# A change to a kernel

A Trainium2 kernel in raw Bass. Each change is traced through the code before it is run; then its result is given, and at the end why.

## The inputs

From the reference program:

~~~python
D_MODEL = 1024
BATCH = 1
SEQ = 256
DEPTH = 2
LRU_WIDTH = 512
LRU_BLOCKS = 8
LRU_BLOCK = LRU_WIDTH // LRU_BLOCKS
LRU_C = 8.0
CONV_WIDTH = 4
RWKV_HEADS = 8
RWKV_HEAD = 64
RWKV_WIDTH = RWKV_HEADS * RWKV_HEAD
W_LORA = 64
A_LORA = 64
G_LORA = 128
LN_X_EPS = 1e-5 * RWKV_HEAD
MLSTM_HEADS = 8
MLSTM_HEAD = 128
MLSTM_WIDTH = MLSTM_HEADS * MLSTM_HEAD
MLSTM_CHUNK = 128
D_FF = 2816
N_EXPERTS = 8
TOP_K = 2
EXPERT_BLOCK = 256
RMS_EPS = 1e-6
EVEN_IN = 2 * LRU_WIDTH + 3 * RWKV_WIDTH + W_LORA + A_LORA + G_LORA
ODD_IN = 2 * MLSTM_WIDTH + 2 * MLSTM_HEADS
kernel_name = 'hybrid_rglru_rwkv7_mlstm_moe'
~~~

The reference program's inputs, by name, type and shape:

~~~text
x: float32 [1, 256, 1024]
l0_norm_mix: float32 [1024]
l0_w_in: float32 [1024, 2816]
l0_conv_w: float32 [4, 512]
l0_conv_b: float32 [512]
l0_gate_a_w: float32 [8, 64, 64]
l0_gate_a_b: float32 [512]
l0_gate_x_w: float32 [8, 64, 64]
l0_gate_x_b: float32 [512]
l0_lru_lambda: float32 [512]
l0_shift_mu: float32 [1792]
l0_w0: float32 [512]
l0_w_up: float32 [64, 512]
l0_a0: float32 [512]
l0_a_up: float32 [64, 512]
l0_g_up: float32 [128, 512]
l0_k_k: float32 [512]
l0_k_a: float32 [512]
l0_r_k: float32 [8, 64]
l0_ln_x_w: float32 [512]
l0_ln_x_b: float32 [512]
l0_w_out: float32 [1024, 1024]
l0_norm_ffn: float32 [1024]
l0_ffn_w1: float32 [1024, 2816]
l0_ffn_w3: float32 [1024, 2816]
l0_ffn_w2: float32 [2816, 1024]
l1_norm_mix: float32 [1024]
l1_w_in: float32 [1024, 2064]
l1_conv_w: float32 [4, 1024]
l1_conv_b: float32 [1024]
l1_wq: float32 [8, 128, 128]
l1_wk: float32 [8, 128, 128]
l1_wv: float32 [8, 128, 128]
l1_ig_b: float32 [8]
l1_fg_b: float32 [8]
l1_mh_norm_w: float32 [1024]
l1_w_out: float32 [1024, 1024]
l1_norm_ffn: float32 [1024]
l1_router: float32 [1024, 8]
l1_moe_w1: float32 [8, 1024, 2816]
l1_moe_w3: float32 [8, 1024, 2816]
l1_moe_w2: float32 [8, 2816, 1024]
final_norm: float32 [1024]
~~~

## The kernel

This version passes the check below. Parts that the changes do not touch are left out, as marked.

~~~python
from contextlib import ExitStack
import numpy as np
import concourse.bass as bass
from concourse import mybir
ALU = mybir.AluOpType
ACT = mybir.ActivationFunctionType
AX = mybir.AxisListType
F32 = mybir.dt.float32
I32 = mybir.dt.int32
U32 = mybir.dt.uint32
U8 = mybir.dt.uint8
P = 128
T = 256
D = 1024
KD = D // P
CH = T // P
# ... lines 17 to 21 left out
NPROD = 7
P1, P6, P5, P7, P4, P2, P3 = range(1, NPROD + 1)
E = 8
HD = 64
# ... lines 26 to 29 left out
SLOTS = 96
# ... lines 31 to 34 left out
STAGES = 2 * E
UNITS = STAGES * KD
PAIRED = E * NB
USLOTS = 10
# ... lines 39 to 42 left out
SMALL = (1, 4, 7)
SMALL_CAP = 64
ORDER = [7] + [SMALL.index(p) if p in SMALL else len(SMALL) + [q for q in range(1, E) if q not in SMALL].index(p) for p in range(1, E)]
# ... lines 46 to 52 left out
    VECS[_name] = NV
    NV += _n
# ... lines 55 to 65 stand in the diff
    c[:, IDENT:IDENT + P] = s == t
    c[:, BLK:BLK + P] = s // HD == t // HD
    c[:, ONES:ONES + P] = 1.0
    c[:, MEAN_D:MEAN_D + P] = 1.0 / D
    c[:, BLKM:BLKM + P] = (s // HD == t // HD) / HD
    c[:, SU:SU + P] = s < t
    c[:, FLOOR:FLOOR + P] = np.where(s <= t, 0.0, 1000.0)
    c[:, IOTA:IOTA + P] = t
# ... lines 74 to 77 left out
    c[:, SHORT:SHORT + E] = [32.0 * (p in SMALL) for p in range(E)]
    c[:, CAPS:CAPS + E] = [SMALL_CAP if p in SMALL else SLOTS for p in range(E)]
    c[:, MEANS + 8] = 1.0 / D
# ... lines 81 to 90 stand in the diff
    c[:, MASKS:MASKS + L] = s < t
    c[:, MASKS + L:MASKS + 2 * L] = s <= t
# ... lines 93 to 100 left out
def hybrid_rglru_rwkv7_mlstm_moe(nc, A, out):
    ctx = ExitStack()
    with ctx:
        def sb(name, shape, dt=F32):
            return ctx.enter_context(nc.sbuf_tensor(name, shape, dt))
        def sem(name):
            return ctx.enter_context(nc.semaphore(name))
        REG = RS * D
        W = sb("W", [P, 3 * REG + D])
# ... lines 110 to 114 left out
        S = sb("S", [P, SLOT9 + 8 * QN])
        cf = sb("cf", [P, NCONST])
        lm = sb("lm", [P, 2 * L], U8)
        vec = sb("vec", [P, NV])
        misc = sb("misc", [P, 96])
        rs = W[:, RC + RS * D:RC + RS * D + T]
        ps = ctx.enter_context(nc.psum_tensor("ps", [P, 8, 512], F32))
        def view(buf, start, pattern, /, **dims):
            n = 1
            for v in dims.values():
                n *= v
            return buf[:, start:start + n].rearrange(pattern, **dims)
        def col(name, j):
            return vec[:, VECS[name] + j:VECS[name] + j + 1]
        def con(at, rows=slice(0, P), n=P):
            return cf[rows, at:at + n]
        WIN_BLOCKS = [(20, 2), (12, 2), (14, 2), (8, 4), (0, 4), (16, 4), (4, 4)]
        win = []
        at = RA
# ... lines 134 to 142 left out
        at = 0
# ... lines 144 to 216 left out
        at = 0
# ... lines 218 to 231 left out
        row = S[0:8, at0:at0 + 10 * T].rearrange("p (n t) -> p n t", n=10)
# ... lines 233 to 236 left out
        at = 0
# ... lines 238 to 243 left out
        SG = view(S, take(E * T), "p (e t) -> p e t", e=E, t=T)
        OH = view(S, take(CH * E * SLOTS), "p (c e s) -> p c e s", c=CH, e=E, s=SLOTS)
        xtok = xn[:, :, :].rearrange("p (c k) t -> p c (k t)", c=CH)
        xsc = x[:, :, :].rearrange("p (c k) t -> p c (k t)", c=CH)
        xback = view(S, SLOT9, "p (c n) -> p c n", c=CH, n=D)
        rowsel = S[:, at - CH * E * SLOTS:at - CH * E * SLOTS + E * SLOTS].rearrange("p (b s) -> p b s", s=32)
        xmv = SG[:, :, :].rearrange("p (c e) t -> p c (e t)", c=CH)
        landed, turned = SG[:, 0:3, :].rearrange("p e t -> p (e t)"), SG[:, 3:6, :].rearrange("p e t -> p (e t)")
        UN = 2 * 4 * QN
        assert at <= PAIR6 + 2 * D <= PAIR4
        slots = [W[:, UN * i:UN * (i + 1)] for i in range(9)] + [S[:, SLOT9:SLOT9 + UN]]
        w13 = [slot.rearrange("p (w q n) -> p w q n", w=2, q=4, n=QN) for slot in slots]
        xg_over = view(W, UN * OVER_SLOTS, "p (e k s) -> p e k s", e=E, k=KD, s=SLOTS)
# ... lines 257 to 260 left out
        ye = W[:, at1:at1 + D]
        rt = W[:, at1 + D:at1 + D + 128].rearrange("p (n e) -> p n e", n=16)
        wrt = view(W, at1 + D - KD * 32, "p (k e) -> p k e", k=KD, e=32)
        parts = dmat[:, 0, 0:T]
# ... lines 265 to 276 stand in the diff
        gidx = sb("gidx", [P, 24], U32)
        chosen_expert = sb("chosen_expert", [1, E], I32)
        srt = hidT[:, :, :, :].rearrange("p b t n -> p (b t n)")
        old4, new4 = [srt[:, i:i + 32].rearrange("p (a e) -> p a e", a=4) for i in (0, 32)]
        key, rank, place = [srt[:, i:i + 8] for i in (64, 72, 80)]
# ... lines 282 to 291 stand in the diff
        in_wo0 = sem("in_wo0")
        in_u = [sem(f"in_u{i}") for i in range(9)] + [in_late]
        in_f13, in_f2 = in_u[0:3], in_u[3:7]
        U_BASE, D_BASE = [4, 4, 3, 1, 1, 1, 1, 0, 0, 3], 1
        in_xm, in_z, in_qkv, in_wo1, in_rt, in_wrt = sem("in_xm"), sem("in_z"), sem("in_qkv"), sem("in_wo1"), sem("in_rt"), sem("in_wrt")
        stored = sem("stored")
# ... lines 298 to 304 stand in the diff
        omm_done, lora_act, kk_sq, kk_sum, kk_root, kk_ready = [sem(n) for n in
            ("omm_done", "lora_act", "kk_sq", "kk_sum", "kk_root", "kk_ready")]
        z_done, sg_done, am_done, a_done, g_done, g_out, cum_done, e_done = [sem(n) for n in
            ("z_done", "sg_done", "am_done", "a_done", "g_done", "g_out", "cum_done", "e_done")]
        lam_exp, sp4_done, lgelu = sem("lam_exp"), sem("sp4_done"), sem("lgelu")
        conv0, lgate, lgate_out, lth, lroot, y_lru = [sem(n) for n in
            ("conv0", "lgate", "lgate_out", "lth", "lroot", "y_lru")]
        ops_done, tr_done, tr_out, pair_done, pair_out, xt_init, m_raw, low_done, scaled = [sem(n) for n in
            ("ops_done", "tr_done", "tr_out", "pair_done", "pair_out", "xt_init", "m_raw", "low_done", "scaled")]
        bonus_out = sem("bonus_out")
        zmm, zcp, xmm, xcp = sem("zmm"), sem("zcp"), sem("xmm"), sem("xcp")
        nv_done, nv_out, u_done, u_out, st_done, st_out, y_done, y_out = [sem(n) for n in
            ("nv_done", "nv_out", "u_done", "u_out", "st_done", "st_out", "y_done", "y_out")]
        ln_mm, ln_c, ln_sq, ln_root, bonus_mm, y_rw = [sem(n) for n in
            ("ln_mm", "ln_c", "ln_sq", "ln_root", "bonus_mm", "y_rw")]
        wo_done, res_done = sem("wo_done"), sem("res_done")
# ... lines 321 to 323 left out
        up_done, silu_done, hid_done, prod = [sem(n) for n in ("up_done", "silu_done", "hid_done", "prod")]
        xw_done, raw_out, tw_done = sem("xw_done"), sem("raw_out"), sem("tw_done")
# ... lines 326 to 332 left out
        gt_done, p1, rows_in, row_m, rows_done, gtr_done, gtok_out = [sem(n) for n in
            ("gt_done", "p1", "rows_in", "row_m", "rows_done", "gtr_done", "gtok_out")]
        xm_out, z_out, conv1, xc_done, qkv_done, qk_out, kv_out = [sem(n) for n in
            ("xm_out", "z_out", "conv1", "xc_done", "qkv_done", "qk_out", "kv_out")]
        kq_done, dlog_done, exp_done, sT_done, nd_done, nd_out = [sem(n) for n in
            ("kq_done", "dlog_done", "exp_done", "sT_done", "nd_done", "nd_out")]
        rden_done, rms_done, yt_done, ytr_done, y1_done = [sem(n) for n in
            ("rden_done", "rms_done", "yt_done", "ytr_done", "y1_done")]
        wrt_done, parts_out, ms_out = sem("wrt_done"), sem("parts_out"), sem("ms_out")
        lg_done, tk_done, tk_out, rt_exp_in, rt_exp, sel_done, pos_done, count_out, slots_done, flag_done = [sem(n) for n in
            ("lg_done", "tk_done", "tk_out", "rt_exp_in", "rt_exp", "sel_done", "pos_done", "count_out", "slots_done", "flag_done")]
        count_done = sem("count_done")
# ... lines 345 to 351 stand in the diff
        in_wf, WF0 = in_wo0, 16
# ... lines 353 to 359 stand in the diff
            s = unit_slot(n, u)
            before = U_BASE[s]
            for m in range(n):
                before += len([v for v in range(UNITS) if unit_slot(m, v) == s])
            return 16 * (before + u // (OVER_SLOTS if n else USLOTS) + 1)
        def pair_slot(n, v):
            return v % (OVER_PAIRS if n else DSLOTS)
        def pair_in(n, v):
            s = pair_slot(n, v)
            before = D_BASE
            for m in range(n):
# ... lines 371 to 377 stand in the diff
            return 0 if n == 0 else 4 * n - 3
        def tiles(n, g):
            return (0, 2) if n == 0 and g // 2 in SMALL else (0, 1, 2)
        def hids(n, g):
            return sum(len(tiles(m, i)) for m in range(n) for i in range(STAGES)) + sum(len(tiles(n, i)) for i in range(g))
        def yts(n):
# ... lines 384 to 391 stand in the diff
            if g in (0, STAGES - 1):
                return ()
# ... lines 394 to 400 stand in the diff
        block = ctx.enter_context(nc.Block())
        TURNS = [("project", i) for i in range(10)] + [("gate", i) for i in range(4)] + [("project", 10)]
# ... lines 403 to 408 left out
        def half(i):
            return slice(HD * i, HD * i + HD)
        def prods(q, i):
            return NPROD * (q - 1) + i
# ... lines 413 to 416 left out
        def _(sp):
# ... lines 418 to 422 left out
            for b, (j0, n) in enumerate(WIN_BLOCKS):
                if b:
                    sp.dma_start(win[b], w[:, :, j0 * P:(j0 + n) * P]).then_inc(in_win[b], 16)
                if b == 1:
                    sp.dma_start(cf[:, ONES:], A["cf"][:, ONES:]).then_inc(in_late, 16)
# ... lines 428 to 439 left out
            for p in range(3, NPAIR):
                if p == 3:
                    sp.wait_ge(up_done, 2)
                else:
                    sp.wait_ge(prod, prods(p - 3, NPROD))
                load13(p)
            sp.wait_ge(prod, prods(8, NPROD))
            load2(1)
            sp.wait_ge(prod, prods(9, NPROD))
            load2(2)
# ... lines 450 to 456 stand in the diff
            sp.wait_ge(prod, prods(NPAIR + 2, NPROD))
            sp.dma_start(wqkv, A["wqkv"].rearrange("p (a h n) -> p a h n", a=3, h=8)).then_inc(in_qkv, 16)
            sp.wait_ge(prod, prods(NPAIR + 3, NPROD))
# ... lines 460 to 475 left out
            def load_u(n, u):
                p, i = divmod(u, 2 * KD)
                src = chosen_rows(u13, p, i, 2 * KD) if p else u13[u]
                sp.dma_start(w13[unit_slot(n, u)], src.rearrange("p (w q n) -> p w q n", w=2, q=4)).then_inc(in_u[unit_slot(n, u)], 16)
# ... lines 480 to 483 left out
            def refill_unit(n, u):
                ahead = OVER_SLOTS if n else USLOTS
                if u + ahead < UNITS:
                    sp.wait_ge(m_u, UNITS * n + u + 1)
# ... lines 488 to 496 left out
            def first_refills():
                for g in range(STAGES):
                    for k in range(KD):
                        refill_unit(0, g * KD + k)
                        if g * KD + k == KD + 2:
                            sp.wait_ge(ix_done, IX0 + 1)
# ... lines 503 to 508 left out
                sp.wait_ge(m_u, LAST + 1)
# ... lines 510 to 547 left out
            with sp.If(over != 0):
                sp.wait_ge(in_wf, WF0 + 16)
                for n in range(1, PASSES):
                    read_experts()
                    sp.wait_ge(m_u, UNITS * n)
                    for i in range(OVER_SLOTS):
                        load_u(n, i)
                    sp.wait_ge(m_d, NB * E * n)
                    for v in range(OVER_PAIRS):
# ... lines 557 to 565 stand in the diff
            for c, i in ((0, 0), (0, 1), (1, 0), (1, 1)):
                sp.wait_ge(xn_done, 3 * KD + 4 + 2 * c + i + 1)
                sp.dma_start(out[c * P:(c + 1) * P, 512 * i:512 * (i + 1)], xtok[:, c, 512 * i:512 * (i + 1)]).then_inc(stored, 16)
# ... lines 569 to 579 stand in the diff
            nc.gpsimd.tensor_copy(XX[:, :, :, :, :].rearrange("p q x j t -> p (q x j) t"),
                                  con(EYE, n=L).unsqueeze(1).broadcast_to([P, 32, L])).then_inc(xt_init, 1)
# ... lines 582 to 585 left out
                                        DSC.rearrange("p j c -> p (j c)").unsqueeze(2).broadcast_to([P, 4 * NC, L]), ALU.mult).then_inc(scaled, 1)
            pool.wait_ge(m_raw, 2)
# ... lines 588 to 600 stand in the diff
            def gather(e):
                if e > 1:
                    pool.wait_ge(xg_done, XG0 + e - 1)
# ... lines 604 to 631 stand in the diff
                return nc.tensor.matmul(o, l, r, start=start, stop=stop, **kw)
            def summed_mean(i, bank, squares):
# ... lines 634 to 636 left out
            def drained(turn):
                kind, i = TURNS[turn]
                if kind == "gate":
                    pe.wait_ge(lgate_out, i + 1)
                elif i in SHIFTED:
# ... lines 642 to 665 left out
            def pair(i):
                c2, kind = divmod(i, 3)
# ... lines 668 to 857 left out
            for i in range(2):
                pe.wait_ge(y_rw, i + 1)
# ... lines 860 to 868 left out
            def product(q, r, first, weights, moving):
# ... lines 870 to 874 left out
                ins.then_inc(prod, 1)
# ... lines 876 to 905 left out
            def down_pair(d):
# ... lines 907 to 916 left out
                ins.then_inc(prod, 1)
# ... lines 918 to 1075 left out
            def gather(n, i):
                e0, e1 = GATHERS[i]
                pe.wait_ge(oh_done, 2 * n + (1 if i == 0 else 2))
                if n:
                    pe.wait_ge(xs_done, XS0 + 2 * CH)
                o, w = (e1 - e0) * SLOTS, KD * n * len(GATHERS)
                for k in range(KD):
                    if i == 0:
                        bank, at = k // 2, (k % 2) * o
                    else:
                        bank, at = 6 + k % 2, 0
                        if k >= 2:
                            pe.wait_ge(m_xg, xgs(n) + 4 + 8 * (i - 1) + k - 1)
                        elif i == 2:
                            pe.wait_ge(m_xg, xgs(n) + 12)
                        else:
                            pe.wait_ge(sg_out, sgs(n) + 3 + k)
                    for c in range(CH):
                        rows = xsc[:, c, :].rearrange("p (m k) -> p k m", k=KD)[:, k, :] if i else xsc[:, c, k * P:(k + 1) * P]
                        ins = mm(ps[:, bank, at:at + o], rows,
                                 OH[:, c, e0:e1, :].rearrange("p e s -> p (e s)"), c == 0, c == 1)
                    if i or k % 2:
                        ins.then_inc(m_gather, 1)
            def slot_rows():
                pe.wait_ge(oh_done, 2)
                for bank, b0, b1 in ((6, 0, 512), (7, 512, E * SLOTS)):
                    for c in range(CH):
                        ins = mm(ps[:, bank, 0:b1 - b0], con(ONES), OH[:, c, :, :].rearrange("p e s -> p (e s)")[:, b0:b1], c == 0, c == 1)
                ins.then_inc(rr_done, 1)
            def scatter_matrices(n):
# ... lines 1106 to 1111 left out
                for i in range(4):
                    if i >= 2:
                        pe.wait_ge(sg_out, sgs(n) + i - 1)
                    for u in range(2):
                        for c in range(CH):
# ... lines 1117 to 1122 stand in the diff
                        pe.wait_ge(m_yout, E)
                    for i in range(2):
                        h = half(i)
                        mm(ps[:, 2 * c + i, :], SG[h, E - 2, c * P:(c + 1) * P], ye[h, 0:512], True, True).then_inc(m_sc, 1)
                    return
                if e == E - 1:
                    pe.wait_ge(m_add, adds(n, e))
                elif c == 0:
                    pe.wait_ge(m_yout, yts(n) + e + 1)
                pe.wait_ge(m_hid, hids(n, min(2 * e + 3, STAGES - 1)) + 1 + c)
                for i in range(2):
                    if e == E - 1 and c == 0:
                        pe.wait_ge(m_yout, yts(n) + e + i + 1)
                        pe.wait_ge(y_half, YH0 + 2 * n + i - 1)
                    ins = mm(ps[:, 2 * c + i, :], SG[:, e, c * P:(c + 1) * P], ye[:, 512 * i:512 * (i + 1)], True, True)
                    if i or e == E - 1:
                        ins.then_inc(m_sc, 1)
            def up(n, g):
                e = g // 2
                if g >= 4 and g % 2 == 0 and n:
                    pe.wait_ge(m_add, adds(n, e - 1))
# ... lines 1144 to 1150 left out
                for k in range(KD):
                    u = g * KD + k
                    pe.wait_ge(in_u[unit_slot(n, u)], unit_in(n, u))
# ... lines 1154 to 1156 left out
                    for t in tiles(n, g):
                        if k == 0 and (n or g):
                            pe.wait_ge(m_hid, hids(*before) + (tiles(*before).index(t) + 1 if t in tiles(*before) else 0))
                        for w in range(2):
                            for q in range(4):
                                ins = mm(ps[32 * q:32 * q + 32, 2 * t + w, 0:QN], rows[:, k, 32 * t:32 * t + 32],
                                         w13[unit_slot(n, u)][:, w, q, :], k == 0, k == KD - 1)
# ... lines 1164 to 1169 stand in the diff
                if p == 0:
# ... lines 1171 to 1176 stand in the diff
                if p == 5:
                    pe.wait_ge(m_ht, hids(n, 2 * e + 2))
# ... lines 1179 to 1181 left out
                for turn in range(2 if n == 0 and e in SMALL else 3):
                    if turn == 2 and n == 0 and e < E - 1:
                        for u in range(2):
                            h, b = divmod(2 * p + u, NB)
                            for g in range(4):
                                ins = mm(ps[32 * g:32 * g + 32, 7, 0:T], hidT[:, h, 1, 32 * b:32 * b + 32], w2p[:, u, T * g:T * (g + 1)],
                                         p == 0 and u == 0, p == NB - 1 and u == 1, skip_group_check=True)
                        continue
                    for g in range(4):
                        i, odd = divmod(g, 2)
                        u, t = (odd, 1) if turn == 2 else (turn, 2 * odd)
                        h, b = divmod(2 * p + u, NB)
                        ins = mm(ps[32 * g:32 * g + 32, 6 + turn // 2, :], hidT[:, h, t, 32 * b:32 * b + 32],
                                 w2p[:, u, 512 * i:512 * (i + 1)], p == 0 and turn != 1, p == NB - 1 and turn != 0,
                                 skip_group_check=True)
# ... lines 1197 to 1235 left out
            with pe.If(over != 0):
                for n in range(1, PASSES):
                    pe.wait_ge(m_add, adds(n, 0))
                    experts(n)
        @block.scalar
        def _(act):
            n = [0]
            def step(ins):
                n[0] += 1
                ins.then_inc(act_seq, 1)
                act.wait_ge(act_seq, n[0])
            A_ = nc.scalar.activation
            act.dma_start(vec[:, :], A["vecs"]).then_inc(in_con, 16)
            act.dma_start(cf[:, 0:ONES], A["cf"][:, 0:ONES]).then_inc(in_con, 16)
# ... lines 1250 to 1274 left out
            A_(mix[0:HD, 12, :], mix[0:HD, 12, :], ACT.Tanh).then_inc(lora_act, 1)
# ... lines 1276 to 1348 left out
            for c in range(NC):
                c2, u = divmod(c, 2)
                act.wait_ge(nv_done, c + 1)
                A_(RHS[half(u), c2, 0].rearrange("p j v -> p (j v)"), ps[half(u), 0, c2 * T:(c2 + 1) * T], ACT.Copy).then_inc(nv_out, 1)
                act.wait_ge(u_done, 2 * c + 1)
                A_(U[half(u), c2, 0].rearrange("p j v -> p (j v)"), ps[half(u), 2, c2 * T:(c2 + 1) * T], ACT.Copy).then_inc(u_out, 1)
# ... lines 1355 to 1367 left out
            for p in range(1, NPAIR):
                act.wait_ge(prod, prods(p, P1))
                A_(u1, ps[:, region(p, 0), 0:T], ACT.Copy).then_inc(u1_out, 1)
                act.wait_ge(prod, prods(p, P2))
# ... lines 1372 to 1375 left out
            for d in range(ND):
                act.wait_ge(prod, prods(NPAIR + d, P1))
# ... lines 1378 to 1428 left out
            def tokens_out(i):
                for c in range(CH):
                    act.wait_ge(tk_done, 2 * i + c + 1)
                    A_(xtok[:, c, 512 * i:512 * (i + 1)], ps[:, 4 + 2 * i + c, :], ACT.Copy).then_inc(tk_out, 1)
# ... lines 1433 to 1458 left out
                    A_(sil[:, i % 2, :], ps[:, 2 * t, 0:QN], ACT.Silu).then_inc(m_silu, 1)
            def expert_out(n, e):
# ... lines 1461 to 1467 stand in the diff
                        A_(ye[:, 0:512], ps[:, 6, :], ACT.Copy)
                        A_(ye[:, 512:768], ps[:, 7, 0:T], ACT.Copy).then_inc(m_yout, 1)
                    return
                act.wait_ge(m_sc, adds(n, e))
                for i in range(2):
                    for b2 in range(1 if e == E - 1 else 2):
                        ins = A_(ye[64 * b2:64 * b2 + 64, 512 * i:512 * (i + 1)], ps[64 * i:64 * i + 64, 6 + b2, :], ACT.Copy)
                    if i or e == E - 1:
                        ins.then_inc(m_yout, 1)
# ... lines 1477 to 1502 left out
            with act.If(over != 0):
                for turn in range(1, PASSES):
                    expert_out(turn - 1, E - 1)
                    if turn == 1:
                        act.wait_ge(in_xr, XR0 + 32)
# ... lines 1508 to 1512 left out
                act.wait_ge(m_sc, adds(PASSES, 0))
            A_(misc[:, 86:87], con(EPS, n=1), ACT.Sqrt)
            expert_out(0, E - 1)
            for c, i in ((0, 0), (0, 1), (1, 0), (1, 1)):
                act.wait_ge(xn_done, 3 * KD + 2 * c + i + 1)
                A_(junk[:, 2 * c + i, :], xtok[:, c, 512 * i:512 * (i + 1)], ACT.Square, accum_out=fsum[:, 2 * c + i:2 * c + i + 1]).then_inc(sq_done, 1)
# ... lines 1519 to 1522 left out
        def _(dve):
            V = nc.vector
            n = {}
            def step(ins, s=dve_seq):
                n[s.name] = n.get(s.name, 0) + 1
                ins.then_inc(s, 1)
                dve.wait_ge(s, n[s.name])
# ... lines 1530 to 1580 left out
            V.tensor_scalar(misc[:, 24:28], SP4, -2.0, None, ALU.mult).then_inc(sp4_done, 1)
# ... lines 1582 to 1625 left out
            def pair(i):
                c2, kind = divmod(i, 3)
# ... lines 1628 to 1689 left out
            for c in range(NC):
                c2, u = divmod(c, 2)
                dve.wait_ge(nv_done, c + 1)
                V.tensor_copy(RHS[half(u), c2, 1].rearrange("p j v -> p (j v)"), ps[half(u), 1, c2 * T:(c2 + 1) * T]).then_inc(nv_out, 1)
# ... lines 1694 to 1696 left out
                V.tensor_copy(U[half(u), c2, 1].rearrange("p j v -> p (j v)"), ps[half(u), 3, c2 * T:(c2 + 1) * T]).then_inc(u_out, 1)
# ... lines 1698 to 1712 left out
            for i in range(2):
# ... lines 1714 to 1720 left out
                V.tensor_tensor(xn[:, 4 + 2 * i:6 + 2 * i, :], y1f[:, j0, :], gate_rw[:, j0, :], ALU.mult).then_inc(y_rw, 1)
# ... lines 1722 to 1789 left out
            for p in range(1, NPAIR):
# ... lines 1791 to 1794 left out
                dve.wait_ge(prod, prods(p, P6))
# ... lines 1796 to 1798 left out
                dve.wait_ge(prod, prods(p, P7))
# ... lines 1800 to 1805 left out
                dve.wait_ge(prod, prods(p, P4))
                V.tensor_tensor(both[2], pair_of(u3), pair_of(r[3]), ALU.add)
                dve.wait_ge(prod, prods(p, P3))
# ... lines 1809 to 1818 left out
            for d in range(ND):
# ... lines 1820 to 1827 left out
                dve.wait_ge(prod, prods(q, P6))
# ... lines 1829 to 1834 left out
                dve.wait_ge(prod, prods(q, P7))
# ... lines 1836 to 1842 left out
                dve.wait_ge(prod, prods(q, P4))
# ... lines 1844 to 1846 left out
                dve.wait_ge(prod, prods(q, P2))
                V.tensor_tensor(x11, x11, r[0], ALU.add).then_inc(res_done, 1)
                scaled_tile(2 * d)
                dve.wait_ge(prod, prods(q, P3))
# ... lines 1851 to 1948 left out
            iota8 = cf[:, IOTA:IOTA + 8]
# ... lines 1950 to 1968 left out
            def gather_matrices(es, scaled):
                for e in es:
                    for c in range(CH):
                        if scaled:
                            ins = V.tensor_scalar(OH[:, c, e, :], con(IOTA, n=SLOTS), rt[:, 14 + c, e:e + 1], rt[:, 6, 4 + c:5 + c], ALU.is_equal, ALU.mult)
                        else:
                            ins = V.tensor_scalar(OH[:, c, e, :], con(IOTA, n=SLOTS), rt[:, 14 + c, e:e + 1], None, ALU.is_equal)
                ins.then_inc(oh_done, 1)
# ... lines 1977 to 1983 stand in the diff
                    for c in range(CH):
                        ins = V.tensor_scalar(OHg[:, e, c, :], con(order), rt[:, 14 + c, e:e + 1], rt[:, 8 + c, e:e + 1], ALU.is_equal, ALU.mult)
# ... lines 1986 to 1990 left out
            V.tensor_copy(old4[:, 3, :], iota8)
            dve.wait_ge(count_done, 1)
            step(V.tensor_copy(old4[:, 2, :], ps[:, 4, 0:8]), count_out)
            step(V.scalar_tensor_tensor(key, old4[:, 2, :], float(E), con(FIRST_KEY, n=E), ALU.mult, ALU.add))
            step(V.tensor_tensor(less, across(key), key.unsqueeze(2).broadcast_to([P, E, E]), ALU.is_lt))
            step(V.reduce_sum(rank, less, AX.X))
            step(V.tensor_tensor(perm, across(rank), con(RANKS, n=E).unsqueeze(2).broadcast_to([P, E, E]), ALU.is_equal))
# ... lines 1998 to 2006 left out
            step(V.tensor_scalar(rt[:, 6, 3:4], rt[:, 6, 2:3], 0.0, None, ALU.is_gt))
            V.tensor_copy(flag[0:1, 0:1], rt[0:1, 6, 3:4]).then_inc(flag_done, 1)
            step(V.tensor_scalar(old4[:, 0:2, :], new4[:, 0:2, :], 31.5, None, ALU.is_gt))
            step(V.tensor_tensor(old4[:, 0:2, :], old4[:, 0:2, :], con(SHORT, n=E).unsqueeze(1).broadcast_to([P, CH, E]), ALU.mult))
            step(V.tensor_tensor(rt[:, 14:16, :], new4[:, 0:2, :], old4[:, 0:2, :], ALU.add))
            for c in range(CH):
                for k in range(2):
                    ins = V.tensor_scalar(chosen[:, c, k, :], iota8, rt[:, 4 + c, k:k + 1], None, ALU.is_equal)
# ... lines 2015 to 2026 stand in the diff
            step(V.tensor_scalar(rt[:, 7, 0:2], rt[:, 6, 0:2], 1.0, None, ALU.add))
            step(V.reciprocal(rt[:, 7, 0:2], rt[:, 7, 0:2]))
            step(V.tensor_tensor(rt[:, 7, 2:4], rt[:, 7, 0:2], rt[:, 6, 0:2], ALU.mult))
            for c in range(CH):
                V.tensor_scalar(rt[:, 8 + c, :], iota8, rt[:, 4 + c, 0:1], rt[:, 7, c:c + 1], ALU.is_equal, ALU.mult)
                ins = V.tensor_scalar(rt[:, 10 + c, :], iota8, rt[:, 4 + c, 1:2], rt[:, 7, 2 + c:3 + c], ALU.is_equal, ALU.mult)
# ... lines 2033 to 2038 left out
            def slots():
                dve.wait_ge(rr_done, RR0 + 1)
                V.tensor_tensor(rowsel[:, 0:16, :], ps[:, 6, :].rearrange("p (b s) -> p b s", s=32),
                                con(PICK, n=32).unsqueeze(1).broadcast_to([P, 16, 32]), ALU.mult)
# ... lines 2043 to 2071 stand in the diff
                                          vec[:, w0:w0 + KD].unsqueeze(2).broadcast_to([P, KD, 32]), ALU.mult)
                ins.then_inc(xg_done, 1)
            def add(n, e, c):
                dve.wait_ge(m_sc, adds(n, e) + c + 1)
                V.tensor_tensor(xtok[:, c, :], xtok[:, c, :], ps[:, 2 * c:2 * c + 2, :].rearrange("p b n -> p (b n)"), ALU.add).then_inc(m_add, 1)
            def add_half(first, c, i, done):
                dve.wait_ge(m_sc, first + 2 * c + i + 1)
                return V.tensor_tensor(xtok[:, c, 512 * i:512 * (i + 1)], xtok[:, c, 512 * i:512 * (i + 1)], ps[:, 2 * c + i, :], ALU.add).then_inc(done, 1)
            def last_out(n):
                dve.wait_ge(m_d, NB * E * (n + 1))
                for i in range(2):
                    V.tensor_copy(ye[64:128, 512 * i:512 * (i + 1)], ps[64 * i:64 * i + 64, 7, :]).then_inc(y_half, 1)
# ... lines 2084 to 2098 left out
            def experts(n):
                hidden(n, 0)
                if n == 0:
                    slots()
                if n == 0:
                    gathered(1)
                hidden(n, 1)
                if n == 0:
# ... lines 2107 to 2125 stand in the diff
                for c, i in ((0, 0), (0, 1), (1, 0), (1, 1)):
                    add_half(adds(n, E - 1), c, i, m_add)
                dve.wait_ge(m_add, adds(n + 1, 0))
# ... lines 2129 to 2131 left out
            with dve.If(over != 0):
                dve.wait_ge(xs_done, XS0 + CH)
                for turn in range(1, PASSES):
                    added(turn - 1)
                    V.tensor_scalar(rt[:, 14:16, :], rt[:, 14:16, :], -float(SLOTS), None, ALU.add).then_inc(pos_shifted, 1)
# ... lines 2137 to 2141 left out
                dve.wait_ge(m_sc, adds(PASSES, 0))
                dve.wait_ge(in_wf, WF0 + 32)
            def scaled(c, i):
                o = slice(512 * i, 512 * (i + 1))
                V.scalar_tensor_tensor(xtok[:, c, o], xtok[:, c, o], frec[:, c:c + 1], wrow[:, o], ALU.mult, ALU.mult).then_inc(xn_done, 1)
# ... lines 2147 to 2170 left out
    for name, at in VECS.items():
# ... lines 2172 to 2220 left out
~~~

## The check

Each version is built for the chip and then run in the instruction-level simulator with its race detector on. The run must end, and the outputs must be finite and agree with the reference within bounds. A version can fail by a data race, a semaphore race, a deadlock, NaN or inf, wrong values, a read of memory that it has not written, or a refusal by the build. The simulator fills memory that was never written with NaN and refuses most reads of bytes that still belong to an earlier tile.

## Change 1, to the kernel above

~~~diff
--- before.py
+++ after.py
@@ -55,11 +55,10 @@
 EPS, MEAN_D, ONES, BLK, IDENT, BLKM, SU, FLOOR, IOTA, ROWS = [2 * (i > 0) + P * (i - (i > 0)) for i in range(10)]
 MASKS, LOW, EYE = ROWS + P, ROWS + 2 * P, ROWS + 2 * P + (LV - 1) * L
 MEANS, PICK = EYE + L, EYE + L + 32
-TOK, QUARTER, SIDE, EVEN, ODD, SPARE6, SPARE7 = [PICK + 32 + i for i in (0, 2, 3, 4, 5, 6, 7)]
+TOK, QUARTER, EVEN, ODD = [PICK + 32 + i for i in (0, 2, 4, 5)]
 RANKS, FIRST_KEY, SHORT, CAPS = [PICK + 40 + E * i for i in range(4)]
 ROWS_LAST = PICK + 40 + 4 * E
 NCONST = ROWS_LAST + P
-YROWS = 2 * T + 1
 def constants():
     s, t = np.arange(P)[:, None], np.arange(P)[None, :]
     c = np.zeros((P, NCONST), np.float32)
@@ -81,10 +80,8 @@
     c[:, PICK:PICK + 32] = s % 32 == np.arange(32)[None, :]
     p = np.arange(P)
     c[:, TOK], c[:, TOK + 1] = p + 1, p + 1 + P
-    c[:, QUARTER], c[:, SIDE] = p // 32, p // 64
+    c[:, QUARTER] = p // 32 - 4
     c[:, EVEN], c[:, ODD] = (p // 32) % 2 == 0, (p // 32) % 2 == 1
-    c[:, SPARE6] = 8 * T
-    c[:, SPARE7] = 16 * T
     c[:, EPS] = 1e-6
     c[:, EPS + 1] = 1e-5 * HD
     s, t = s % L, np.arange(L)[None, :]
@@ -265,12 +262,12 @@
         assert at1 + D + 128 <= 3 * REG + D
         LAST = UNITS - KD
         wrow = slots[LAST % USLOTS][:, 0:D]
-        yback = [slots[(LAST - 2 + a) % USLOTS][:, D * c:D * (c + 1)] for a in range(2) for c in range(CH)]
+        slot_sel = view(cf, MASKS, "p (s t) -> p s t", s=2, t=T)
+        token_of = (rt[:, 0:2, :], rt[:, 12:14, :])
         fsum, ftot, frec = misc[:, 88:92], misc[:, 92:94], misc[:, 94:96]
         junk = hidT[:, :, :, :].rearrange("p b t n -> p (b t n)")[:, 0:2048].rearrange("p (c n) -> p c n", c=4)
         vrow, tok4 = misc[:, 0:24], misc[:, 24:48]
-        v6, t6, t7 = misc[:, 48:56], misc[:, 56:64], misc[:, 64:72]
-        zero = S[:, 11584:11584 + D]
+        v6 = misc[:, 48:56]
         gb = sb("gb", [8, 2])
         idx = sb("idx", [P, CH, 8], U32)
         flag = sb("flag", [1, 1], I32)
@@ -282,10 +279,8 @@
         less, perm = [srt[:, i:i + 64].rearrange("p (a e) -> p a e", a=8) for i in (96, 160)]
         moved = srt[:, 256:512].rearrange("p (a b e) -> p a b e", a=4, b=8)
         chosen = srt[:, 512:544].rearrange("p (c k e) -> p c k e", c=CH, k=2)
-        sidx = idx
-        y_rows = nc.dram_tensor("y_rows", (YROWS, D), F32, kind="Internal").ap()
         m_rows = nc.dram_tensor("m_rows", (8, T), F32, kind="Internal").ap()
-        x_rows = nc.dram_tensor("x_rows", (T + 1, D), F32, kind="Internal").ap()
+        x_rows = nc.dram_tensor("x_rows", (T, D), F32, kind="Internal").ap()
         in_x, in_con, in_late = sem("in_x"), sem("in_con"), sem("in_late")
         in_d = [sem(f"in_d{i}") for i in range(7)] + [in_x]
         in_win = in_d[0:7]
@@ -298,7 +293,7 @@
         in_x2, in_win2, in_small0 = in_xm, in_z, in_wo1
         in_m, IM0 = in_con, 32
         in_xr, XR0 = in_xm, 32
-        dve_seq, act_seq, pool_seq = sem("dve_seq"), sem("act_seq"), sem("pool_seq")
+        dve_seq, act_seq = sem("dve_seq"), sem("act_seq")
         sq_done, mean_done, root_done, xn_done = sem("sq_done"), sem("mean_done"), sem("root_done"), sem("xn_done")
         zeroed, sum_done = sem("zeroed"), sem("sum_done")
         proj, part, mixed, lgact = sem("proj"), sem("part"), sem("mixed"), sem("lgact")
@@ -345,7 +340,7 @@
         oh_done, ohg_done, sgt_done, sg_out = [sem(n) for n in ("oh_done", "ohg_done", "sgt_done", "sg_out")]
         m_u, m_silu, m_hid, m_ht, m_d, m_yout, m_sc, m_add, m_gather, m_xg = [sem(n) for n in
             ("m_u", "m_silu", "m_hid", "m_ht", "m_d", "m_yout", "m_sc", "m_add", "m_gather", "m_xg")]
-        pool_io, g_in, y_sent = sem("pool_io"), sem("g_in"), sem("y_sent")
+        pool_io, g_in, sel_made = sem("pool_io"), sem("g_in"), sem("sel_made")
         pos_shifted, PS0 = flag_done, 1
         xs_done, XS0 = lam_exp, 1
         y_half, YH0 = xt_init, 1
@@ -353,7 +348,7 @@
         rr_done, RR0 = z_done, 1
         ix_done, IX0 = sp4_done, 1
         xg_done, XG0 = omm_done, 3
-        ADDS = 4
+        ADDS = 4 * E
         def unit_slot(n, u):
             return u % (OVER_SLOTS if n else USLOTS)
         def unit_in(n, u):
@@ -371,7 +366,7 @@
                 before += len([i for i in range(PAIRED) if pair_slot(m, i) == s])
             return 16 * (before + v // (OVER_PAIRS if n else DSLOTS) + 1)
         def adds(n, e):
-            return 0 if n == 0 else ADDS + (2 * E + 2) * (n - 1) + 2 * e
+            return 4 * e if n == 0 else ADDS + (2 * E + 2) * (n - 1) + 2 * e
         def xgs(n):
             return 0 if n == 0 else 20 * n - 16
         def sgs(n):
@@ -384,8 +379,6 @@
             return 0 if n == 0 else (E + 1) * n - 1
         def gins(e):
             return sum(16 * len(tiles(0, 2 * i)) for i in range(1, e + 1))
-        def sents(e):
-            return sum(16 if i in SMALL else 32 for i in range(e))
         SQ = {"mix0": 0, "ffn0": 1, "mix1": 2, "ffn1": 3, "final": 4}
         def pairs_behind(g, k):
             e, turns = (g - 1) // 2, {}
@@ -394,7 +387,7 @@
             if g == 1:
                 turns = {3: (0,), 5: (1,), 6: (2,), 7: (3, 4)}
             elif g % 2:
-                turns = {1: (0,), 3: (1,), 5: (2,), 7: (3, 4)}
+                turns = {2: (0,), 4: (1,), 5: (2,), 7: (3, 4)}
             else:
                 turns = {1: (5,), 2: (6,), 4: (7,), 5: (8,), 7: (9, 10)}
             return [(e, p) for p in turns.get(k, ())]
@@ -450,7 +443,6 @@
             w = A["l1_w_in"].rearrange("(k p) n -> p k n", p=P)
             sp.wait_ge(prod, prods(NPAIR, NPROD))
             sp.dma_start(wxm, w[:, :, 0:D]).then_inc(in_xm, 16)
-            sp.wait_ge(pool_io, 16 * 5)
             sp.dma_start(wgt, A["wgt"].rearrange("p (k n) -> p k n", k=KD)).then_inc(in_rt, 16)
             sp.wait_ge(prod, prods(NPAIR + 1, NPROD))
             load2(3)
@@ -557,9 +549,9 @@
                         load_d(n, v)
                     if n == 1:
                         sp.wait_ge(m_add, adds(1, 0))
-                        sp.wait_ge(pool_io, 16 * 11)
+                        sp.wait_ge(pool_io, 16 * CH)
                         for c in range(CH):
-                            sp.dma_start(xback[:, c, :], x_rows[1 + P * c:1 + P * (c + 1), :]).then_inc(in_xr, 16)
+                            sp.dma_start(xback[:, c, :], x_rows[P * c:P * (c + 1), :]).then_inc(in_xr, 16)
                     refills(n)
                 sp.wait_ge(m_u, UNITS * PASSES)
                 sp.dma_start(wrow, A["wf"].broadcast_to([P, D])).then_inc(in_wf, 16)
@@ -569,11 +561,6 @@
             sp.wait_ge(stored, 16 * 4)
         @block.gpsimd
         def _(pool):
-            n = [0]
-            def step(ins):
-                n[0] += 1
-                ins.then_inc(pool_seq, 1)
-                pool.wait_ge(pool_seq, n[0])
             nc.gpsimd.memset(lxp[:, :, 0:3], 0.0).then_inc(zeroed, 1)
             pool.wait_ge(in_late, 48)
             pool.wait_ge(proj, 1)
@@ -588,13 +575,6 @@
             for lv in range(2, LV):
                 nc.gpsimd.tensor_tensor(ML[:, lv - 1].rearrange("p q j t -> p (q j) t"), M[:, :, :, :].rearrange("p q j t -> p (q j) t"),
                                         con(LOW + (lv - 1) * L, n=L).unsqueeze(1).broadcast_to([P, 16, L]), ALU.mult).then_inc(low_done, 1)
-            pool.wait_ge(y_rw, 2)
-            pool.wait_ge(prod, prods(2, NPROD))
-            step(nc.gpsimd.memset(zero, 0.0))
-            pool.dma_start(x_rows[0:1, :], zero[0:1, :]).then_inc(pool_io, 16)
-            for i in range(2 * CH):
-                pool.dma_start(y_rows[1 + P * i:1 + P * (i + 1), :], zero).then_inc(pool_io, 16)
-            pool.wait_ge(pool_io, 16 * 5)
             pool.wait_ge(res_done, 16)
             nc.gpsimd.memset(xmp[:, :, 0:3], 0.0).then_inc(zeroed, 1)
             nc.gpsimd.memset(vx[:, :, :, P:P + 1], 1.0).then_inc(zeroed, 1)
@@ -604,28 +584,13 @@
                 for b in tiles(0, 2 * e):
                     nc.gpsimd.indirect_dma_start(landed[:, T * b:T * (b + 1)], None, x_rows.rearrange("r (i n) -> (r i) n", i=4),
                                                  bass.IndirectOffsetOnAxis(ap=gidx[:, 3 * e + b:3 * e + b + 1], axis=0),
-                                                 bounds_check=4 * (T + 1) - 1, oob_is_err=False).then_inc(g_in, 16)
+                                                 bounds_check=4 * T - 1, oob_is_err=False).then_inc(g_in, 16)
             pool.wait_ge(xs_done, XS0 + CH)
             for c in range(CH):
-                pool.dma_start(x_rows[1 + P * c:1 + P * (c + 1), :], xmv[:, c, :]).then_inc(pool_io, 16)
-            pool.wait_ge(pool_io, 16 * 7)
+                pool.dma_start(x_rows[P * c:P * (c + 1), :], xmv[:, c, :]).then_inc(pool_io, 16)
             pool.wait_ge(ix_done, IX0 + 1)
-            for e in range(1, 3):
+            for e in range(1, E):
                 gather(e)
-            for e in range(E - 1):
-                pool.wait_ge(m_yout, e + 1)
-                nc.gpsimd.indirect_dma_start(y_rows.rearrange("r (h n) -> (r h) n", h=2), bass.IndirectOffsetOnAxis(ap=sidx[:, 0, e:e + 1], axis=0),
-                                             ye[:, 0:512], None, bounds_check=2 * YROWS - 1, oob_is_err=False).then_inc(y_sent, 16)
-                if e not in SMALL:
-                    nc.gpsimd.indirect_dma_start(y_rows.rearrange("r (h n) -> (r h) n", h=4), bass.IndirectOffsetOnAxis(ap=sidx[:, 1, e:e + 1], axis=0),
-                                                 ye[:, 512:768], None, bounds_check=4 * YROWS - 1, oob_is_err=False).then_inc(y_sent, 16)
-                if e + 3 < E:
-                    gather(e + 3)
-            pool.wait_ge(y_sent, sents(E - 1))
-            pool.wait_ge(in_u[unit_slot(0, UNITS - 1)], unit_in(0, UNITS - 1))
-            for a in range(2):
-                for c in range(CH):
-                    pool.dma_start(yback[2 * a + c], y_rows[1 + T * a + P * c:1 + T * a + P * (c + 1), :]).then_inc(pool_io, 16)
         @block.tensor
         def _(pe):
             def mm(o, l, r, start, stop, **kw):
@@ -1117,6 +1082,24 @@
                             ins = nc.tensor.transpose(ps[:, 6 + i % 2, u * T + c * P:u * T + (c + 1) * P], OHg[:, 2 * i + u, c, :], con(IDENT))
                     ins.then_inc(sgt_done, 1)
             def scatter(n, e, c):
+                if n == 0 and e < E - 1:
+                    if c == 0:
+                        pe.wait_ge(m_yout, e + 1)
+                        pe.wait_ge(sel_made, e + 1)
+                    else:
+                        pe.wait_ge(m_add, adds(0, e) + 2)
+                    t = slice(c * P, (c + 1) * P)
+                    for i in range(2):
+                        ins = mm(ps[:, 6 + i, :], slot_sel[half(i), 0, t], ye[half(i), 0:512], True, e in SMALL, skip_group_check=True)
+                        if e in SMALL:
+                            ins.then_inc(m_sc, 1)
+                    for odd in range(2) if e not in SMALL else ():
+                        for i in range(2):
+                            g = slice(HD * i + 32 * odd, HD * i + 32 * odd + 32)
+                            ins = mm(ps[:, 6 + i, T * odd:T * odd + T], slot_sel[g, 1, t], ye[g, 512:768], False, odd == 1, skip_group_check=True)
+                            if odd:
+                                ins.then_inc(m_sc, 1)
+                    return
                 if n == 0:
                     if c == 0:
                         pe.wait_ge(m_hid, hids(0, STAGES))
@@ -1164,6 +1147,8 @@
                     ins.then_inc(m_u, 1)
                     if n == 0 and g == 0 and k < 2:
                         gather_first(k + 2)
+                    if n == 0 and g % 2 and g >= 3 and k < CH:
+                        scatter(0, (g - 3) // 2, k)
                     for e2, p in pairs_behind(g, k) if n == 0 else ():
                         down(0, e2, p)
             def down(n, e, p):
@@ -1171,6 +1156,8 @@
                     pe.wait_ge(m_ht, hids(n, 2 * e + 1))
                     if n or e:
                         pe.wait_ge(m_yout, yts(n) + e)
+                    if n == 0 and e:
+                        pe.wait_ge(m_add, adds(0, e))
                     if n == 0 and e == 0:
                         pe.wait_ge(ix_done, IX0 + 1)
                         pe.wait_ge(sg_out, 1)
@@ -1461,7 +1448,7 @@
                 act.wait_ge(m_d, NB * (E * n + e + 1))
                 if n == 0:
                     if e:
-                        act.wait_ge(y_sent, sents(e))
+                        act.wait_ge(m_sc, adds(0, e))
                     if e in SMALL:
                         A_(ye[:, 0:512], ps[:, 6, :], ACT.Copy).then_inc(m_yout, 1)
                     else:
@@ -1977,7 +1964,7 @@
             def row_matrices(es):
                 for e in es:
                     for c in range(CH):
-                        ins = V.tensor_scalar(OH[:, c, e, :], con(IOTA, n=SLOTS), rt[:, 14 + c, e:e + 1], rt[:, c, e:e + 1], ALU.is_equal, ALU.mult)
+                        ins = V.tensor_scalar(OH[:, c, e, :], con(IOTA, n=SLOTS), rt[:, 14 + c, e:e + 1], con(TOK + c, n=1), ALU.is_equal, ALU.mult)
                 return ins
             def scatter_rows(es, order):
                 for e in es:
@@ -2015,12 +2002,6 @@
             step(ins)
             step(V.tensor_tensor(chosen, chosen, place.unsqueeze(1).unsqueeze(1).broadcast_to([P, CH, 2, E]), ALU.mult))
             step(V.reduce_sum(rt[:, 4:6, 0:2], chosen, AX.X))
-            for c in range(CH):
-                ins = V.tensor_scalar(rt[:, c, :], iota8, rt[:, 4 + c, 1:2], float(T), ALU.is_equal, ALU.mult)
-            step(ins)
-            for c in range(CH):
-                ins = V.tensor_scalar(rt[:, c, :], rt[:, c, :], con(TOK + c, n=1), None, ALU.add)
-            step(ins)
             step(V.tensor_tensor(rt[:, 6, 0:2], rt[:, 2:4, 1], rt[:, 2:4, 0], ALU.subtract))
             step(V.tensor_tensor(rt[:, 6, 0:2], rt[:, 6, 0:2], rt[:, 6, 4:6], ALU.mult), rt_exp_in)
             dve.wait_ge(rt_exp, 1)
@@ -2043,29 +2024,35 @@
                 step(V.tensor_tensor(rowsel[:, 16:24, :], ps[:, 7, 0:T].rearrange("p (b s) -> p b s", s=32),
                                      con(PICK, n=32).unsqueeze(1).broadcast_to([P, 8, 32]), ALU.mult))
                 step(V.reduce_sum(vrow, rowsel, AX.X))
-                step(V.tensor_scalar(tok4, vrow, T + 0.5, -float(T), ALU.is_gt, ALU.mult))
-                step(V.tensor_tensor(tok4, tok4, vrow, ALU.add))
                 vr = vrow.rearrange("p (e b) -> p e b", b=3)
                 step(V.tensor_scalar(v6, vr[:, :, 0], con(EVEN, n=1), None, ALU.mult))
                 step(V.scalar_tensor_tensor(v6, vr[:, :, 2], con(ODD, n=1), v6, ALU.mult, ALU.add))
-                V.tensor_scalar(t6, v6, 0.0, con(SPARE6, n=1), ALU.is_equal, ALU.mult)
-                step(V.tensor_scalar(t7, vr[:, :, 1], 0.0, con(SPARE7, n=1), ALU.is_equal, ALU.mult))
-                V.scalar_tensor_tensor(t6, v6, 2.0, t6, ALU.mult, ALU.add)
-                step(V.scalar_tensor_tensor(t7, vr[:, :, 1], 4.0, t7, ALU.mult, ALU.add))
-                V.tensor_scalar(sidx[:, 0, :], t6, con(SIDE, n=1), None, ALU.add)
-                V.tensor_scalar(sidx[:, 1, :], t7, con(QUARTER, n=1), None, ALU.add)
+                for c in range(CH):
+                    V.tensor_scalar(token_of[0][:, c, :], v6, -1.0 - P * c, None, ALU.add)
+                    V.tensor_scalar(token_of[1][:, c, :], vr[:, :, 1], -1.0 - P * c, None, ALU.add)
+                step(V.tensor_scalar(tok4, vrow, 0.0, 8.0 * T, ALU.is_equal, ALU.mult))
+                step(V.tensor_scalar(vrow, vrow, 4.0, con(QUARTER, n=1), ALU.mult, ALU.add))
+                V.tensor_tensor(gidx[:, :], tok4, vrow, ALU.add)
                 dve.wait_ge(sgt_done, 1)
-                dve.wait_ge(pool_io, 16 * 7)
+                dve.wait_ge(pool_io, 16 * CH)
                 V.tensor_copy(SG[:, E - 2, :], ps[:, 7, T:2 * T]).then_inc(sg_out, 1)
-                step(V.tensor_scalar(vrow[:, 0:21], tok4[:, 0:21], 0.0, 8.0 * T, ALU.is_equal, ALU.mult))
-                step(V.tensor_scalar(tok4, tok4, 4.0, con(QUARTER, n=1), ALU.mult, ALU.add))
-                V.tensor_copy(gidx[:, 21:24], tok4[:, 21:24])
-                V.tensor_tensor(gidx[:, 0:21], tok4[:, 0:21], vrow[:, 0:21], ALU.add).then_inc(ix_done, 1)
+                V.memset(landed, 0.0).then_inc(ix_done, 1)
+            def slots_of(e):
+                for a in range(1 if e in SMALL else 2):
+                    for c in range(CH):
+                        ins = V.tensor_scalar(slot_sel[:, a, c * P:(c + 1) * P], con(IOTA), token_of[a][:, c, e:e + 1], None, ALU.is_equal)
+                ins.then_inc(sel_made, 1)
+            def scattered(e, c):
+                for i in range(2):
+                    o = slice(512 * i, 512 * (i + 1))
+                    dve.wait_ge(m_sc, adds(0, e) + 2 * c + i + 1)
+                    V.scalar_tensor_tensor(xtok[:, c, o], ps[:, 6 + i, :], rt[:, 8 + c, e:e + 1], xtok[:, c, o], ALU.mult, ALU.add).then_inc(m_add, 1)
             def gathered(e):
                 dve.wait_ge(g_in, gins(e))
                 for b in tiles(0, 2 * e):
                     ins = V.transpose(turned[:, T * b:T * (b + 1)], landed[:, T * b:T * (b + 1)])
                 step(ins)
+                V.memset(landed, 0.0)
                 w0 = VECS["moe_norm"]
                 for b in tiles(0, 2 * e):
                     ins = V.tensor_tensor(xg[:, (e + 1) % 2, :, 32 * b:32 * b + 32], turned[:, T * b:T * (b + 1)].rearrange("p (k s) -> p k s", k=KD),
@@ -2107,19 +2094,17 @@
                     gathered(2)
                 for e in range(E):
                     if e < E - 1:
+                        if n == 0:
+                            slots_of(e)
                         hidden(n, 2 * e + 2)
+                        for c in range(CH) if n == 0 else ():
+                            scattered(e, c)
                         hidden(n, 2 * e + 3)
                         if n == 0 and e + 3 < E:
                             gathered(e + 3)
                         if n:
                             for c in range(CH):
                                 add(n, e, c)
-                    elif n == 0:
-                        dve.wait_ge(pool_io, 16 * 11)
-                        for a in range(2):
-                            for c in range(CH):
-                                ins = V.scalar_tensor_tensor(xtok[:, c, :], yback[2 * a + c], rt[:, 7, 2 * a + c:2 * a + c + 1], xtok[:, c, :], ALU.mult, ALU.add)
-                            step(ins)
                 if n:
                     last_out(n)
             def added(n):
~~~

### Trace

1. Hunks in order.
- Constants: SIDE, SPARE6, SPARE7 and YROWS go; QUARTER becomes `p // 32 - 4`.
- Views: `yback`, `t6`, `t7`, `zero` and `sidx` go. `slot_sel` covers 512 columns of `cf` from MASKS; `token_of` covers `rt` rows 0:2 and 12:14.
- DRAM: `y_rows` goes; `x_rows` loses row 0.
- Semaphores: `pool_seq` and `y_sent` go, `sel_made` comes, ADDS is 32, `adds(0,e)=4e`.
- `pairs_behind`: odd g from 3 starts at k=2.
- SP: wait on `pool_io` 80 removed, 176 becomes 32.
- Pool: zeroing, scatter DMAs and read-back removed; gathers 1..7 in one loop.
- PE: new `scatter(0,e,c)` into banks 6 and 7; new `m_add` wait in `down`.
- ACT: `y_sent` wait becomes `m_sc`.
- DVE: simpler `row_matrices`; new `slots` arithmetic, `slots_of`, `scattered`, and memsets of `landed`.

2. Gather indices. A filled slot has `vrow` = token+1. The new value is 4(token+1) + q - 4 = 4·token + q, at most 1023. This matches `bounds_check=4 * T - 1` and rows written at `x_rows[P * c:...]`. An empty slot gets 2048 + q - 4, so 2044..2047, and is skipped. Skipped rows leave `landed` untouched. Could that be unwritten or stale? `V.memset(landed, 0.0).then_inc(ix_done, 1)` precedes gather 1. The memset in `gathered(e)` follows the stepped transpose and precedes `xg_done`, and gather e+1 waits for `XG0 + e`. Zeros are always there.

3. Overlap of that first memset with `xmv`, which covers all of SG. DVE waits `pool_io` 16·2=32, and only two plain DMAs now increment it. Both x_rows stores have therefore landed before SG[6] and `landed` are overwritten. `ix_done` follows that wait, so Pool's gathers also read finished DRAM rows. The gidx write comes before the memset on the same in-order queue, and the increment is on the later instruction.

4. Does the order inside `slots` destroy an input? `v6` is stepped; `token_of` reads `v6` and `vr[:, :, 1]`; then `tok4` is stepped, and only then is `vrow` rewritten, also stepped. gidx reads both afterwards. The token_of writes precede the later steps and are complete before `slots_of`.

5. Selection values. Partition p of even quarter holds block 0 and odd holds block 2, through EVEN and ODD. Token 200: c=0 gives 200, no IOTA match; c=1 gives 72, match. Empty: -1 and -129, no match. OH now carries TOK, at most 256, summed by ones, and every slot has at most one token.

6. Layout against `down`. Turns 0 and 1 put column half i on partitions 64i, block 0 at +0 and block 2 at +32. `slot_sel[half(i), 0, t]` with `ye[half(i), 0:512]` into bank 6+i agrees. Block 1 puts column quarter g on partitions 32g. The PE code uses rows 64i+32·odd into columns T·odd of bank 6+i, which is quarter 2i+odd. It agrees. SMALL experts lack block 1 and skip it.

7. Accumulation flags. The first matmul per bank is start=True over 128 partitions and 512 columns, so every bit is set; the later 256-column ones add. Row starts 0, 32, 64, 96 are legal by the Trainium skill's TensorE page. The PSUM page warns of different row tiles writing one bank × quadrant: bank 6 receives rows 0:64, 0:32, then 32:64, with a bank 7 matmul between. That is an exposure on silicon with no semaphore between the writes. They are one engine's, in queue order; whether the simulator flags it is not shown.

8. Counts. Small: 2 `m_sc` per c. Others: only odd==1 increments, again 2 per c. So 4 per expert, 28 after e=6, 32 after the last four. `m_add` matches: four in `scattered`, four in `added`. Overflow starts at adds(1,0)=32.

9. Banks 6 and 7 for e=0: at g=3, k=0 PE waits `m_yout` 1 and `sel_made` 1; ACT has copied both banks out. c=1 at k=1 waits `m_add` 2, both reads of c=0. `down(0,1,0)` at k=2 waits `m_add` 4. Middle e=3: g=9, `m_yout` 4, `m_add` 14, then down 4 waits 16. Last e=6: g=15, `m_yout` 7, `m_add` 26; down 7 then waits 28. DVE reads bank 6 only after its final matmul, while PE works in bank 7.

10. Reuse of `ye` and `slot_sel`. ACT waits `m_sc` 4e before rewriting `ye`, so scatter e-1 has read it. `slots_of(e)` follows `scattered(e-1,1)`, whose last wait is `m_sc` 4(e-1)+4. Both close.

11. Could a cycle form? Scatter e stands inside up(2e+3) and needs expert_out(e). ACT's loop is omitted, yet the passing `down(0,e+1,0)` at g=2e+3, k=1 already needed `m_yout` e+1, so expert_out(e) precedes Silu(2e+3) for e≤5. For e=6 g=15 had no pairs, so that proof lapses; only the uniformity of the omitted loop speaks for it. DVE: `slots_of(e)` and `hidden(2e+2)` need only up(2e+2), issued earlier; `scattered` then waits on PE, which at k=0 needs `m_hid` of g=2e+2, done. No cycle shows. The down pairs of e finish at g=2e+2, k=7, before scatter e.

12. `slot_sel` against live constants. MASKS to LOW is 128, so two L of 64; EYE+L is MEANS, at MASKS+128+(LV-1)·64+64. With six levels for L=64 that is exactly 512. The LV line is left out. PICK is read before `slots_of(0)` in any case.

13. Removed waits. The SP wait on 80 protected the removed `zero` fill. SP still waits prod(NPAIR), and PE passed `y_rw` 2 before those products. Pool's memsets of `xmp` and `vx` keep `res_done` 16. No printed Pool line still calls `step`.

14. `xtok` is updated from e=0 now. Printed PE gathers read `xsc`, and the x_rows stores read `xmv`, so no printed reader wants the old value. The gate `rt[:, 8 + c, e:e + 1]` is what `scatter_rows` uses; the line merging rows 8 and 10 is left out, as are other users of rows 12:14. The final `add_half` call outside overflow is also left out; its `first` argument must be 28.

15. Weighing: all printed counts, indices and bank hand-overs close. The riskiest new access is PE rewriting bank 6 for c=1 while DVE may read it, closed by `pe.wait_ge(m_add, adds(0, e) + 2)`. Left over are the row-tile writes of step 7 and unseen lines (LV, ACT order at e=6, final add). A pass is forecast.

Verdict before the run: it passes the check (chance of passing: 76 in 100).

### Result

The version failed with a data race.

~~~text
PsumBankConflict: PSUM bank conflict (core 0): PE WRITE(ps) and the earlier PE WRITE(ps) both use PSUM bank 6, partitions 0-31, and nothing orders them: the earlier instruction is PE instruction #2896 and engine PE is only synchronized with PE instructions through #2877. PSUM collision: two Tensor Engine matmuls from different row tiles (stationary operands at SBUF partitions 0 and 32, tiling mode 32x128) write the same PSUM bank quadrant (partitions 0-127 and 0-127) without ordering. The PE array runs different row tiles of one tiling mode concurrently; on trn2 this is NRT error 1004 (PSUM_COLLISION) at 4 or more fp32 columns per matmul and silently wrong sums at 1-2 columns.
Prior Instruction I-8480 :  PE Matmult out=[dt.float32@ps_set+3072:[[4096, 128], [1, 256]]] in=[dt.float32@W_set+34048:[[34816, 32], [1, 256]], dt.float32@cf_set+1410:[[1898, 32], [1, 128]]] start_tensor_calc=False stop_tensor_calc=False tile_size=(32, 128) tile_position=(0, 0) 
Current Instruction I-8482 :  PE Matmult out=[dt.float32@ps_set+3328:[[4096, 128], [1, 256]]] in=[dt.float32@W_set+1148160:[[34816, 32], [1, 256]], dt.float32@cf_set+62146:[[1898, 32], [1, 128]]] start_tensor_calc=False stop_tensor_calc=True tile_size=(32, 128) tile_position=(32, 0)  update:S[m_sc]++1
~~~

## Trying a fix

Step 7 found it: I-8480 (rows 0:32, `odd` 0) and I-8482 (rows 32:64, `odd` 1) are unordered row-tile writes to bank 6; bank 7 repeats it. Each bank needs one row tile. Masking `ye` by quarter parity supplies that and keeps two `m_sc` per token half.

~~~diff
--- before.py
+++ after.py
@@ -1094,10 +1094,6 @@
                         if e in SMALL:
                             ins.then_inc(m_sc, 1)
-                    for odd in range(2) if e not in SMALL else ():
-                        for i in range(2):
-                            g = slice(HD * i + 32 * odd, HD * i + 32 * odd + 32)
-                            ins = mm(ps[:, 6 + i, T * odd:T * odd + T], slot_sel[g, 1, t], ye[g, 512:768], False, odd == 1, skip_group_check=True)
-                            if odd:
-                                ins.then_inc(m_sc, 1)
+                    for i in range(2) if e not in SMALL else ():
+                        mm(ps[:, 6 + i, :], slot_sel[half(i), 1, t], ye[half(i), 512:1024], False, True, skip_group_check=True).then_inc(m_sc, 1)
                     return
                 if n == 0:
@@ -1454,5 +1450,6 @@
                     else:
                         A_(ye[:, 0:512], ps[:, 6, :], ACT.Copy)
-                        A_(ye[:, 512:768], ps[:, 7, 0:T], ACT.Copy).then_inc(m_yout, 1)
+                        A_(ye[:, 512:768], ps[:, 7, 0:T], ACT.Copy, scale=con(EVEN, n=1))
+                        A_(ye[:, 768:1024], ps[:, 7, 0:T], ACT.Copy, scale=con(ODD, n=1)).then_inc(m_yout, 1)
                     return
                 act.wait_ge(m_sc, adds(n, e))
~~~

Bank 6 is now written only from rows 0:64 and bank 7 only from rows 64:128; EVEN and ODD zero the wrong quarter, so the 64-row sum adds nothing foreign. Counts stay. New risks are the last quarter of `ye`, which aliases the router's spent `wrt`, and a tensor scale on `ACT.Copy`. The unseen order of ACT at e=6 and the final `add_half` base could still hide a second fault. A pass is more likely than not. Chance of passing: 77 in 100.

The patched version passed the check.

The run confirms that the patch cures the fault while the scatter stays on TensorE; it was not run on a chip. It gives up the 32-row packing and adds one ACT copy per expert outside SMALL. "Bank 6 is now written only from rows 0:64" and the same claim for bank 7 hold for this scatter alone: `down` writes both banks from full-row `hidT`. "Each bank needs one row tile" is stricter than the rule: a real wait between the two row tiles would also have served. Calling `wrt` "spent" was a guess at left-out lines, which the pass supports.

## Why change 1 failed

The rule is in the message and on the Trainium skill's PSUM page: two different row tiles of one tiling mode may not write one bank × quadrant unordered, and disjoint columns do not help. Before the change experts 0 to 6 left `ye` by DMA, and the last expert's half-row matmuls gave each bank a single row tile.

A chip would be harmed: each matmul writes 256 fp32 columns, and the page measured error 1004 from four columns up. This kernel on a chip: not run.

The trace in hindsight. Step 7 reached the pair, called it "an exposure on silicon", then let it go with "one engine's, in queue order; whether the simulator flags it is not shown". The PSUM page gives the ordering of different row tiles to software, and the bank 7 matmul between orders nothing. The slice `g`, the bank `6 + i` and the lack of a wait between the two `odd` trips were all printed. Step 15 kept this as a leftover and named an `m_add` hand-over as riskiest instead.

Step 15's claim that all printed bank hand-overs close is false. Step 12's open width is settled by the message: row stride 1898 gives 512 columns from MASKS to MEANS. The patched version's pass bears out the final `add_half` base and the ACT order at e=6, which steps 14 and 11 left open.

To carry over. When a change splits a matmul's contraction rows over several row tiles, list the row tile and the PSUM bank × quadrant of each piece: two different row tiles of one tiling mode on one bank × quadrant need a wait or an explicit drain between them, even with disjoint columns and one engine.
